# A change to a kernel

A Trainium2 kernel in Tile. Each change is traced through the code before it is run; then its result is given, and at the end why.

## The inputs

From the reference program:

~~~python
D_MODEL = 1024
BATCH = 1
SEQ = 256
DEPTH = 2
N_A_LAYERS = DEPTH // 2
N_B_LAYERS = DEPTH - N_A_LAYERS
N_DENSE = (DEPTH + 1) // 2
N_MOE = DEPTH // 2
CONV_K = 31
N_HEADS = 16
HEAD_DIM = D_MODEL // N_HEADS
MOBA_BLOCK = 256
MOBA_TOPK = 3
Q_CHUNK = 32
D_FF = ((8 * D_MODEL // 3 + 255) // 256) * 256
N_EXPERTS = 8
TOP_K_EXPERTS = 2
D_FF_EXPERT = 7 * D_MODEL // 2
ALPHA = (2.0 * DEPTH) ** 0.25
BETA = (8.0 * DEPTH) ** -0.25
LN_EPS = 1e-5
NEG_INF = -1e30
ADA_INIT = 0.5
kernel_name = "yoco_conformer_moba_deepnorm_moe"
_drawn_inputs = setup_inputs
def setup_inputs(seed: int = 0) -> dict:
    key = jax.random.key(seed)
    ks = jax.random.split(key, 32)
    D = D_MODEL
    def nrm(k, shape, std):
        return jax.random.normal(k, shape, dtype=jnp.float32) * std
    return {
        "x": nrm(ks[0], (BATCH, SEQ, D), 1.0),
        "c": nrm(ks[1], (BATCH, D), 1.0),
        "ada_w": nrm(ks[2], (DEPTH, D, 6 * D), ADA_INIT * D ** -0.5),
        "ada_b": nrm(ks[3], (DEPTH, 6 * D), 0.01),
        "ln_g": 1.0 + nrm(ks[4], (DEPTH, 2, D), 0.05),
        "ln_b": nrm(ks[5], (DEPTH, 2, D), 0.01),
        "conv_in_w": nrm(ks[6], (N_A_LAYERS, D, 2 * D), D ** -0.5),
        "conv_in_b": nrm(ks[7], (N_A_LAYERS, 2 * D), 0.01),
        "conv_dw_w": nrm(ks[8], (N_A_LAYERS, CONV_K, D), CONV_K ** -0.5),
        "conv_dw_b": nrm(ks[9], (N_A_LAYERS, D), 0.01),
        "conv_norm_g": 1.0 + nrm(ks[10], (N_A_LAYERS, D), 0.05),
        "conv_norm_b": nrm(ks[11], (N_A_LAYERS, D), 0.01),
        "conv_out_w": nrm(ks[12], (N_A_LAYERS, D, D), BETA * D ** -0.5),
        "conv_out_b": nrm(ks[13], (N_A_LAYERS, D), 0.01),
        "kv_ada_w": nrm(ks[14], (D, 2 * D), ADA_INIT * D ** -0.5),
        "kv_ada_b": nrm(ks[15], (2 * D,), 0.01),
        "w_kv": nrm(ks[16], (D, 2 * D), D ** -0.5),
        "w_q": nrm(ks[17], (N_B_LAYERS, D, D), D ** -0.5),
        "w_o": nrm(ks[18], (N_B_LAYERS, D, D), BETA * D ** -0.5),
        "ffn_w13": nrm(ks[19], (N_DENSE, D, 2 * D_FF), D ** -0.5),
        "ffn_w2": nrm(ks[20], (N_DENSE, D_FF, D), BETA * D_FF ** -0.5),
        "router_w": nrm(ks[21], (N_MOE, D, N_EXPERTS), D ** -0.5),
        "router_b": nrm(ks[22], (N_MOE, N_EXPERTS), 0.01),
        "moe_w13": nrm(ks[23], (N_MOE, N_EXPERTS, D, 2 * D_FF_EXPERT), D ** -0.5),
        "moe_w2": nrm(ks[24], (N_MOE, N_EXPERTS, D_FF_EXPERT, D), BETA * D_FF_EXPERT ** -0.5),
    }
def setup_inputs(seed=0):
    import zlib
    import numpy as np
    out = dict(_drawn_inputs(seed))
    spreads = {}
    factors = {'ada_b': 3.382,
     'conv_in_b': 5.185,
     'conv_dw_b': 4.795,
     'conv_norm_g': 2.732,
     'conv_norm_b': 20.804,
     'conv_out_b': 3.24,
     'kv_ada_b': 5.922,
     'router_b': 3.058}
    for name, (base, spread) in spreads.items():
        noise = np.random.default_rng([zlib.crc32(name.encode()), seed]).standard_normal(out[name].shape)
        drawn = base * np.exp(spread * noise) if base else spread * noise
        out[name] = jnp.asarray(drawn.astype(out[name].dtype))
    for name, factor in factors.items():
        out[name] = (out[name] * factor).astype(out[name].dtype)
    return out
~~~

## The kernel

This version passes the check below. Parts that the changes do not touch are left out, as marked.

~~~python
import math
from contextlib import ExitStack
import numpy as np
import concourse.bass as bass
import concourse.tile as tile
from concourse import mybir
from concourse.masks import make_identity
from concourse._compat import with_exitstack
F32 = mybir.dt.float32
F32R = mybir.dt.float32r
I32 = mybir.dt.int32
U32 = mybir.dt.uint32
AF = mybir.ActivationFunctionType
ALU = mybir.AluOpType
AX = mybir.AxisListType
P = 128
D = 1024
KB = D // P
S = 256
NT = S // P
CK = 31
H = 16
DH = 64
FF = 2816
NE = 8
FE = 3584
CAP = 128
ALPHA = (2.0 * 2) ** 0.25
EPS = 1e-5
SLOPES = [2.0 ** (-8.0 * (h + 1) / H) for h in range(H)]
MASKED = 2.56e32
_INS = ["x", "c", "ada_w", "ada_b", "ln_g", "ln_b", "conv_in_w", "conv_in_b", "conv_dw_w", "conv_dw_b",
        "conv_norm_g", "conv_norm_b", "conv_out_w", "conv_out_b", "kv_ada_w", "kv_ada_b", "w_kv", "w_q",
        "w_o", "ffn_w13", "ffn_w2", "router_w", "router_b", "moe_w13", "moe_w2"]
CONV_VECTOR = (((0, 0, CK), (2, 0, CK)), ((4, 0, CK), (5, 16, CK)))
CONV_POOL = ((1, 0, CK), (3, 0, CK), (5, 0, 16))
CONV_TENSOR = (6, 7)
@with_exitstack
def build(ctx: ExitStack, tc: tile.TileContext, a: dict, dbg: dict | None = None):
    nc = tc.nc
    cpool = ctx.enter_context(tc.tile_pool(name="cpool", bufs=1))
    wraw = ctx.enter_context(tc.tile_pool(name="wraw", bufs=6))
    wsp = ctx.enter_context(tc.tile_pool(name="wsp", bufs=3))
    act = ctx.enter_context(tc.tile_pool(name="act", bufs=1))
    tmp = ctx.enter_context(tc.tile_pool(name="tmp", bufs=2))
    small = ctx.enter_context(tc.tile_pool(name="small", bufs=2))
    psum = ctx.enter_context(tc.tile_pool(name="psum", bufs=4, space=bass.MemoryType.PSUM))
    def dump(name, ap):
        if dbg is not None and name in dbg:
            nc.sync.dma_start(dbg[name], ap)
    def after(*ins):
        stack = ExitStack()
        for i in ins:
            stack.enter_context(tc.issue_after(i.ins))
        return stack
    def mmps(name):
        return psum.tile([P, 512], F32, tag="mm", name=name, bufs=3)
    def accps(name):
        return psum.tile([P, 512], F32, tag="acc", name=name)
    def sideps(name):
        return psum.tile([P, 512], F32, tag="side", name=name, bufs=1)
    crows = small.tile([KB, P], F32, tag="crows", name="crows", bufs=1)
    nc.sync.dma_start(crows[:], a["c"][0].rearrange("(k p) -> k p", p=P))
    ident = cpool.tile([P, P], F32, name="ident")
    make_identity(nc, ident)
    ones = cpool.tile([P, P], F32, name="ones")
    nc.gpsimd.memset(ones[:], 1.0)
    ps = mmps("ps_c")
    nc.tensor.transpose(ps[:, :KB], crows[:], ident[:KB, :KB])
    cact = cpool.tile([P, KB], F32, name="cact")
    nc.scalar.activation(cact[:], ps[:, :KB], AF.Sigmoid)
    nc.vector.tensor_tensor(cact[:], cact[:], ps[:, :KB], op=ALU.mult)
    crep = cpool.tile([P, KB, 32], F32, name="crep")
    nc.vector.tensor_copy(crep[:], cact[:, :, None].to_broadcast([P, KB, 32]))
    C_IN_B, C_DW_B, C_NG, C_NB, C_LNG, C_LNB = 0, 16, 24, 32, 40, 72
    xtm = act.tile([P, NT, D], F32, tag="xtm", name="xtm")
    def columns():
        nc.sync.dma_start(xtm[:], a["x"][0].rearrange("(t p) d -> p t d", p=P))
        rows = tmp.tile([104, P], F32, tag="h32", name="rows")
# ... lines 80 to 86 left out
        dwrows = tmp.tile([124, 2, P], F32, tag="g32", name="dwrows")
        nc.sync.dma_start(dwrows[:], a["conv_dw_w"][0].rearrange("j (k p) -> (j k) p", p=P)
                            .rearrange("(u r) p -> r u p", u=2))
        cols = cpool.tile([P, 104], F32, name="cols")
        ps = mmps("ps_cols")
        nc.tensor.transpose(ps[:, :104], rows[:], ident[:104, :104])
        nc.vector.tensor_copy(cols[:], ps[:, :104])
        dwT = cpool.tile([P, CK * KB], F32, name="dwT")
        ps = mmps("ps_dw")
        for u in range(2):
            nc.tensor.transpose(ps[:, u * 124:(u + 1) * 124], dwrows[:, u, :], ident[:124, :124])
        nc.vector.tensor_copy(dwT[:], ps[:, :248])
        xT = act.tile([P, KB, S], F32, tag="big0", name="xT")
        for q in range(KB // 2):
            ps = mmps(f"x_tr{q}")
            for j in range(2):
                for t in range(NT):
                    k = 2 * q + j
                    nc.tensor.transpose(ps[:, j * S + t * P:j * S + (t + 1) * P], xtm[:, t, k * P:(k + 1) * P], ident[:])
            nc.scalar.activation(xT[:, 2 * q:2 * q + 2, :].rearrange("p k s -> p (k s)"), ps[:], AF.Copy)
        return cols, dwT, xT
    spare = {"e2_0_256": ("cd", 4), "eu0_1024_0": ("cd", 4), "eu0_1024_1": ("xtm", 1)}
    def load(src, shape, name):
        if name in spare:
            tag, bufs = spare.pop(name)
            t = act.tile([P] + list(shape), F32, tag=tag, name=name, bufs=bufs)
        else:
            t = wraw.tile([P] + list(shape), F32, tag="raw", name=name)
        nc.sync.dma_start(t[:], src)
        return t
    last_split, last_mm, last_norm = [], [], []
    def split(raw, shape, name, spare=False):
        if spare:
            hi, lo = [act.tile([P] + list(shape), F32R, tag="cd", name=f"{name}_{u}", bufs=4) for u in "hl"]
        else:
            hi = wsp.tile([P] + list(shape), F32R, tag="whi", name=name + "_h")
            lo = wsp.tile([P] + list(shape), F32R, tag="wlo", name=name + "_l")
        ia = nc.scalar.activation(hi[:], raw[:], AF.Copy)
        iv = nc.vector.tensor_tensor(lo[:], raw[:], hi[:].bitcast(F32), op=ALU.subtract)
        last_split[:] = [ia, iv]
        return hi, lo
    def wtile(src, shape, name, spare=False):
        return split(load(src, shape, name), shape, name, spare)
    def mm3(out, l, r, start, stop):
        (lh, ll), (rh, rl) = l, r
        nc.tensor.matmul(out, lh, rh, start=start, stop=False)
        nc.tensor.matmul(out, ll, rh, start=False, stop=False)
        return nc.tensor.matmul(out, lh, rl, start=False, stop=stop)
    class Ada:
        def __init__(self, w, b, name):
            self.w, self.b, self.name, self.k, self.raw = w, b, name, [0, 0], {}
            self.ps = sideps(name + "_ps")
        def fetch(self, h, n=KB // 2):
            for q in range(self.k[h], min(KB // 2, self.k[h] + n)):
                if (h, q) not in self.raw:
                    self.raw[h, q] = load(self.w[q * 2 * P:(q + 1) * 2 * P, h * D:(h + 1) * D]
                                          .rearrange("(j p) n -> p j n", p=P), [2, D], f"{self.name}_w{h}{q}")
        def step(self, h, n=KB // 2):
            self.fetch(h, n)
            for q in range(self.k[h], min(KB // 2, self.k[h] + n)):
                raw = self.raw.pop((h, q))
                for j in range(2):
                    for g in range(4):
                        nc.tensor.matmul(self.ps[32 * g:32 * g + 32, h * 256:(h + 1) * 256], crep[:, 2 * q + j, :],
                                         raw[:, j, g * 256:(g + 1) * 256], start=(q == 0 and j == 0),
                                         stop=(q == KB // 2 - 1 and j == 1))
            self.k[h] = min(KB // 2, self.k[h] + n)
        def done(self, h):
            self.step(h)
            bias = tmp.tile([P, 256], F32, tag="adab", name=f"{self.name}_b{h}", bufs=2)
            nc.sync.dma_start(bias[:], self.b[h * D:(h + 1) * D].rearrange("(g n) -> g n", g=4)[:, None, :]
                              .to_broadcast([4, 32, 256]))
            e = small.tile([P, 256], F32, tag="adae", name=f"{self.name}_e{h}", bufs=2)
            nc.vector.tensor_tensor(e[:], self.ps[:, h * 256:(h + 1) * 256], bias[:], op=ALU.add)
            return e
    def ada_cols(e, name):
        c = small.tile([P, KB], F32, tag="adac", name=name + "_c", bufs=9)
        ps = mmps(name + "_tr")
        for m in range(2):
            nc.tensor.transpose(ps[:, m * P:(m + 1) * P], e[:, m * P:(m + 1) * P], ident[:])
        nc.vector.tensor_copy(c[:].rearrange("p (g m) -> p g m", g=4),
                              ps[:, :2 * P].rearrange("p (m g r) -> p g m r", m=2, g=4)[:, :, :, 0])
        return c
    def row_parts(e, name):
        for g in range(4):
            ps = mmps(f"{name}_ps{g}")
            gs = slice(32 * g, 32 * g + 1)
            nc.tensor.matmul(ps[:, :256], ones[gs, :], e[gs, :], start=True, stop=True)
            yield slice(g * 256, (g + 1) * 256), ps[:, :256]
    def gate_row(e, name):
        r = act.tile([P, D], F32, tag="grow", name=name, bufs=1)
        for sl, ps in row_parts(e, name):
            nc.scalar.activation(r[:, sl], ps, AF.Copy, bias=1.0)
        return r
    def row_bcast(src, name, tag="row", bufs=2):
        r = act.tile([P, D], F32, tag=tag, name=name, bufs=bufs)
        nc.sync.dma_start(r[:], src[None, :].to_broadcast([P, D]))
        return r
    def affine(sc, sh, ln, name):
        A = small.tile([P, KB], F32, tag="affA", name=name + "_A", bufs=4)
        B = small.tile([P, KB], F32, tag="affB", name=name + "_B", bufs=4)
        if ln is None:
            nc.vector.tensor_scalar(A[:], sc, 1.0, None, op0=ALU.add)
            nc.vector.tensor_copy(B[:], sh)
        else:
            g = cols[:, C_LNG + 8 * ln:C_LNG + 8 * ln + 8]
            b = cols[:, C_LNB + 8 * ln:C_LNB + 8 * ln + 8]
            nc.vector.scalar_tensor_tensor(A[:], sc, 1.0, g, op0=ALU.add, op1=ALU.mult)
            nc.vector.scalar_tensor_tensor(B[:], sc, 1.0, b, op0=ALU.add, op1=ALU.mult)
            nc.vector.tensor_tensor(B[:], B[:], sh, op=ALU.add)
        return A, B
    def pair8(name, tag, shape=(KB, S)):
        n = {"ab": 2, "cd": 4}[tag]
        return [act.tile([P] + list(shape), F32R, tag=tag, name=f"{name}_{u}", bufs=n) for u in "hl"]
    def to_dmajor(src, name):
        pss = [accps(f"{name}_tr{q}") for q in range(KB // 2)]
        for t in range(NT):
            for q in range(KB // 2):
                for j in range(2):
                    k = 2 * q + j
                    tr = nc.tensor.transpose(pss[q][:, j * S + t * P:j * S + (t + 1) * P],
                                             src[:, t, k * P:(k + 1) * P], ident[:])
        last_mm[:] = [tr]
        return pss
    def modulate(pss, aff, name, tag):
        (A, B), (hh, hl) = aff, pair8(name, tag)
        for q, ps in enumerate(pss):
            h32 = tmp.tile([P, 2, S], F32, tag="h32", name=f"{name}_f{q}")
            ks = slice(2 * q, 2 * q + 2)
            for j in range(2):
                k = 2 * q + j
                la = nc.scalar.activation(h32[:, j, :], ps[:, j * S:(j + 1) * S], AF.Identity,
                                          scale=A[:, k:k + 1], bias=B[:, k:k + 1])
            nc.vector.tensor_copy(hh[:, ks, :], h32[:])
            lv = nc.vector.tensor_tensor(hl[:, ks, :], h32[:], hh[:, ks, :].bitcast(F32), op=ALU.subtract)
        return (hh, hl), (la, lv)
    def rstd_of(var, name, n=1):
        w = small.tile([P, 3, n], F32, tag=f"lnw{n}", name=name + "_w")
        v, t, r = w[:, 0], w[:, 1], w[:, 2]
        nc.vector.tensor_scalar(v, var, EPS, None, op0=ALU.add)
        nc.vector.tensor_scalar(t.bitcast(I32), v.bitcast(I32), 1, None, op0=ALU.arith_shift_right)
        nc.vector.tensor_scalar(r.bitcast(I32), t.bitcast(I32), -1, 0x5F3759DF, op0=ALU.mult, op1=ALU.add)
        nc.vector.tensor_scalar(v, v, -0.5, None, op0=ALU.mult)
        for _ in range(3):
            if n == 1:
                nc.vector.scalar_tensor_tensor(t, r, v, r, op0=ALU.mult, op1=ALU.mult)
            else:
                nc.vector.tensor_tensor(t, r, r, op=ALU.mult)
                nc.vector.tensor_tensor(t, t, v, op=ALU.mult)
            nc.vector.scalar_tensor_tensor(r, t, 1.5, r, op0=ALU.add, op1=ALU.mult)
        return r
    def post_ln(acc, G, XB, name):
        xhat = XB if acc is None else act.tile([P, NT, D], F32, tag="big0", name=name)
        for t in range(NT):
            st = small.tile([P, 2, 6], F32, tag="bnst", name=f"{name}_st{t}")
            for n in range(2):
                sl = slice(n * 512, (n + 1) * 512)
                if acc is not None:
                    nc.vector.tensor_tensor(xhat[:, t, sl], acc[t][n][:], G[:, sl], op=ALU.mult)
                    nc.vector.tensor_tensor(xhat[:, t, sl], xhat[:, t, sl], XB[:, t, sl], op=ALU.add)
                nc.vector.bn_stats(st[:, n, :], xhat[:, t, sl])
            mv = small.tile([P, 2], F32, tag="bnmv", name=f"{name}_mv{t}")
            nc.vector.bn_aggr(mv[:], st[:])
            r = rstd_of(mv[:, 1:2], f"{name}_{t}")
            last_norm[:] = [nc.vector.tensor_scalar(xhat[:, t, :], xhat[:, t, :], mv[:, 0:1], r, op0=ALU.subtract,
                                                    op1=ALU.mult)]
        return xhat
    def ln_rows(ln):
        l, i = divmod(ln, 2)
        return row_bcast(a["ln_g"][l, i], f"lng{ln}"), row_bcast(a["ln_b"][l, i], f"lnb{ln}")
    def next_xb(xhat, rows, name):
        xb = act.tile([P, NT, D], F32, tag="xtm", name=name)
        g, b = rows
        for t in range(NT):
            for n in range(2):
                ns = slice(n * 512, (n + 1) * 512)
                nc.vector.scalar_tensor_tensor(xb[:, t, ns], xhat[:, t, ns], ALPHA, g[:, ns], op0=ALU.mult,
                                               op1=ALU.mult)
        for t in range(NT):
            for n in range(2):
                ns = slice(n * 512, (n + 1) * 512)
                nc.vector.scalar_tensor_tensor(xb[:, t, ns], b[:, ns], ALPHA, xb[:, t, ns], op0=ALU.mult, op1=ALU.add)
        return xb
    def rows_tm(acc, tiles, nrows):
        for t in range(NT):
            ts = slice(t * P, (t + 1) * P)
            for n in range(2):
                cs = slice(n * 512, (n + 1) * 512)
                for r0, (gh, gl, b0), (wh, wl) in tiles:
                    for j in range(2):
                        last_mm[:] = [mm3(acc[t][n][:], (gh[:, b0 + j, ts], gl[:, b0 + j, ts]), (wh[:, j, cs], wl[:, j, cs]),
                            r0 + j * P == 0, r0 + j * P == nrows - P)]
    def row_tile(w, r0, name, spare=False):
        return wtile(w[r0:r0 + 2 * P, :].rearrange("(k p) n -> p k n", p=P), [2, D], f"{name}{r0}", spare)
    def proj_tm(hT, w, name, behind=()):
        acc = [[accps(f"{name}_a{t}{n}") for n in range(2)] for t in range(NT)]
        tiles = [(q * 2 * P, (hT[0], hT[1], 2 * q), w[q] if isinstance(w, list) else row_tile(w, q * 2 * P, name))
                 for q in range(KB // 2)]
        for i, part in enumerate((tiles[:1], tiles[1:2], tiles[2:])):
            with after(*behind[i:i + 1]):
                rows_tm(acc, part, D)
        return acc
    def coltile(w, c0, width, q, name):
        n = 2048 // width
        return wtile(w[q * n * P:(q + 1) * n * P, c0:c0 + width].rearrange("(k p) n -> p k n", p=P), [n, width],
                     f"{name}_{q}")
    def colchunk(w, c0, width, name, lead=()):
        return list(lead) + [coltile(w, c0, width, q, name) for q in range(len(lead), KB * width // 2048)]
    def dmajor(ps, tiles, hT):
        k0 = 0
        for wh, wl in tiles:
            n = wh.shape[1]
            for f in range(2 * len(ps)):
                out = ps[f // 2][:, f % 2 * S:(f % 2 + 1) * S]
                fs = slice(f * P, (f + 1) * P)
                for k in range(n):
                    mm3(out, (wh[:, k, fs], wl[:, k, fs]), (hT[0][:, k0 + k, :], hT[1][:, k0 + k, :]),
                        k0 + k == 0 and f % 2 == 0, k0 + k == KB - 1 and f % 2 == 1)
            k0 += n
    aw, ab = a["ada_w"], a["ada_b"]
    def ada_group(l, g, name):
        return Ada(aw[l, :, g * 2048:(g + 1) * 2048], ab[l, g * 2048:(g + 1) * 2048], name)
# ... lines 309 to 313 left out
    def tap_w(i, j):
        return dwT[:, j * KB + i:j * KB + i + 1]
    def conv_diag(i, u):
        dgs[i, u] = act.tile([P, 16, P], F32, tag="cd", name=f"dg{i}_{u}", bufs=4)
        for j in range(16 * u, min(CK, 16 * u + 16)):
            nc.scalar.activation(dgs[i, u][:, j % 16, :], ident[:], AF.Copy, scale=tap_w(i, j))
# ... lines 320 to 323 left out
    A, B = affine(c00c[:], c00h[:], None, "aff0")
    hT = pair8("h0", "ab")
    for q in range(KB // 2):
        ks = slice(2 * q, 2 * q + 2)
# ... lines 328 to 331 left out
    U = act.tile([P, KB, S + CK - 1], F32, tag="big0", name="U")
    nc.gpsimd.memset(U[:, :, 0:CK - 1], 0.0)
    dw = act.tile([P, KB, S], F32, tag="cd", name="dw", bufs=4)
    win = a["conv_in_w"][0]
    def conv_vector(grp):
        dst, ps = {}, [accps(f"cvv{i}") for i, _, _ in grp]
        for u, (i, j0, j1) in enumerate(grp):
            dst[i] = dw[:, i, :] if j0 == 0 else tmp.tile([P, S], F32, tag="g32", name=f"cp{i}")[:]
# ... lines 340 to 350 left out
    def conv_pool(i, j0, j1):
        nc.scalar.activation(dw[:, i, :], U[:, i, j0:j0 + S], AF.Identity, scale=tap_w(i, j0),
                             bias=cols[:, C_DW_B + i:C_DW_B + i + 1])
        for b0 in range(j0 + 1, j1, 4):
            pr = tmp.tile([P, 4, S], F32, tag="gm", name=f"pr{i}_{b0}")
            for j in range(b0, min(j1, b0 + 4)):
                nc.scalar.activation(pr[:, j - b0, :], U[:, i, j:j + S], AF.Copy, scale=tap_w(i, j))
                nc.gpsimd.tensor_tensor(dw[:, i, :], dw[:, i, :], pr[:, j - b0, :], op=ALU.add)
    def conv_tensor(i):
        ps = mmps(f"cv{i}")
        for j in range(CK):
            nc.tensor.matmul(ps[:, :S], dgs[i, j // 16][:, j % 16, :], U[:, i, j:j + S], start=(j == 0),
                             stop=(j == CK - 1))
        nc.scalar.activation(dw[:, i, :], ps[:, :S], AF.Identity, bias=cols[:, C_DW_B + i:C_DW_B + i + 1])
    for ch in range(4):
        wg = colchunk(win, D + ch * 256, 256, f"cig{ch}")
        ps = mmps(f"cgp{ch}")
        sg = tmp.tile([P, 2, S], F32, tag="h32", name=f"sg{ch}")
# ... lines 369 to 374 left out
        ps = mmps(f"cap{ch}")
        dmajor([ps], wa, hT)
        for j in range(2):
            i = ch * 2 + j
            nc.vector.scalar_tensor_tensor(U[:, i, CK - 1:], ps[:, j * S:(j + 1) * S],
                                           cols[:, C_IN_B + i:C_IN_B + i + 1], sg[:, j, :],
                                           op0=ALU.add, op1=ALU.mult)
    for i, j0, j1 in CONV_POOL:
        conv_pool(i, j0, j1)
    parts = {}
    for grp in CONV_VECTOR:
        parts.update(conv_vector(grp))
    bout = row_bcast(a["conv_out_b"][0], "bout")
    e01 = ada_group(0, 1, "e01")
    e01.step(0)
    conv_tensor(CONV_TENSOR[0])
    conv_diag(CONV_TENSOR[1], 1)
    conv_tensor(CONV_TENSOR[1])
    G01 = gate_row(e01.done(0), "G01")
    c01h = ada_cols(e01.done(1), "c01h")
    for i, j0, j1 in (p for grp in CONV_VECTOR for p in grp):
        if j0:
            nc.vector.tensor_tensor(dw[:, i, :], dw[:, i, :], parts[i], op=ALU.add)
    nc.vector.tensor_tensor(bout[:], bout[:], G01[:], op=ALU.mult)
    nc.vector.scalar_tensor_tensor(xtm[:], xtm[:], ALPHA, bout[:, None, :].to_broadcast([P, NT, D]),
                                   op0=ALU.mult, op1=ALU.add)
    lnr = ln_rows(0)
    dump("U", U[:, :, CK - 1:])
    dump("dw", dw[:])
    wout = [row_tile(a["conv_out_w"][0], q * 2 * P, "cout", q == 3) for q in range(KB // 2)]
    bst = small.tile([P, NT, KB // 2, 6], F32, tag="cnst", name="cn_st", bufs=1)
    for i, k0 in enumerate((0, 2, 4, 6)):
        ps = mmps(f"cn_tr{k0}")
        for t in range(NT):
            for j in range(2):
                nc.tensor.transpose(ps[:, t * S + j * P:t * S + (j + 1) * P], dw[:, k0 + j, t * P:(t + 1) * P], ident[:])
        for t in range(NT):
            nc.vector.bn_stats(bst[:, t, i, :], ps[:, t * S:(t + 1) * S])
    mv = small.tile([P, NT, 2], F32, tag="cnmv", name="cn_mv", bufs=1)
    for t in range(NT):
        nc.vector.bn_aggr(mv[:, t, :], bst[:, t])
    rn = small.tile([P, 2, NT], F32, tag="cnrn", name="cn_rn", bufs=1)
    rc = rstd_of(mv[:, :, 1], "cn", n=NT)
    dgm = tmp.tile([P, 2 * NT, P], F32, tag="g32", name="cn_dg")
    for t in range(NT):
        nc.vector.tensor_scalar(dgm[:, t, :], ident[:], rc[:, t:t + 1], None, op0=ALU.mult)
    nc.vector.scalar_tensor_tensor(rn[:, 0, :], mv[:, :, 0], -1.0, rc, op0=ALU.mult, op1=ALU.mult)
    for t in range(NT):
        nc.vector.tensor_scalar(dgm[:, NT + t, :], ident[:], rn[:, 0, t:t + 1], None, op0=ALU.mult)
    e02 = ada_group(0, 2, "e02")
    c02c = ada_cols(e02.done(0), "c02c")
    psr = accps("cn_rows")
    for u in range(2):
        rows = nc.tensor.matmul(psr[:, u * S:(u + 1) * S], ones[:],
                                dgm[:, u * NT:(u + 1) * NT, :].rearrange("p t c -> p (t c)"), start=True, stop=True)
    zh, zl = pair8("z", "ab")
    for q in range(KB // 2):
        ks = slice(2 * q, 2 * q + 2)
        for u, op in enumerate((ALU.mult, ALU.add)):
            nc.vector.tensor_tensor(dw[:, ks, :], dw[:, ks, :],
                                    psr[:, None, u * S:(u + 1) * S].to_broadcast([P, 2, S]), op=op)
        z32 = tmp.tile([P, 2, S], F32, tag="h32", name=f"z{q}")
        for j in range(2):
            k = 2 * q + j
            nc.scalar.activation(z32[:, j, :], dw[:, k, :], AF.Silu, scale=cols[:, C_NG + k:C_NG + k + 1],
                                 bias=cols[:, C_NB + k:C_NB + k + 1])
        nc.scalar.activation(zh[:, ks, :], z32[:], AF.Copy)
        nc.vector.tensor_tensor(zl[:, ks, :], z32[:], zh[:, ks, :].bitcast(F32), op=ALU.subtract)
    acc = proj_tm((zh, zl), wout, "cout")
    w13, w2 = a["ffn_w13"][0], a["ffn_w2"][0]
    lead = [coltile(w13, 0, 512, 0, "fa0")]
    with after(*last_mm):
        G02e = e02.done(1)
    xh0 = post_ln(acc, G01, xtm, "xh0")
    dump("xh0", xh0[:])
    hT, last = modulate(to_dmajor(xh0, "x1"), affine(c02c[:], c01h[:], 0, "aff1"), "h1", "ab")
    G02 = gate_row(G02e, "G02")
    ekv = Ada(a["kv_ada_w"], a["kv_ada_b"], "ekv")
    acc = [[accps(f"ff_a{t}{n}") for n in range(2)] for t in range(NT)]
    def ffn_up(c0, width, lead=()):
        nb = width // P
        gt = act.tile([P, 2, nb, S], F32R, tag="cd", name=f"gt{c0}", bufs=4)
        gh, gl = gt[:, 0], gt[:, 1]
        ss = []
        wa = colchunk(w13, c0, width, f"fa{c0}", lead)
        pss = [mmps(f"fap{c0}_{q}") for q in range(nb // 2)]
        dmajor(pss, wa, hT)
        for q, ps in enumerate(pss):
            ss.append(tmp.tile([P, 512], F32, tag="h32", name=f"s{c0}_{q}"))
            nc.scalar.activation(ss[q][:], ps[:], AF.Silu)
        wb = colchunk(w13, FF + c0, width, f"fb{c0}")
        pss = [mmps(f"fbp{c0}_{q}") for q in range(nb // 2)]
        dmajor(pss, wb, hT)
        for q, ps in enumerate(pss):
            g = tmp.tile([P, 512], F32, tag="g32", name=f"g{c0}_{q}")
            nc.vector.tensor_tensor(g[:], ss[q][:], ps[:], op=ALU.mult)
            ghq = gh[:, 2 * q:2 * q + 2, :].rearrange("p k s -> p (k s)")
            nc.scalar.activation(ghq, g[:], AF.Copy)
            nc.vector.tensor_tensor(gl[:, 2 * q:2 * q + 2, :].rearrange("p k s -> p (k s)"), g[:],
                                    ghq.bitcast(F32), op=ALU.subtract)
        return [(c0 + 2 * q * P, (gh, gl, 2 * q)) for q in range(nb // 2)]
    def ffn_down(parts):
        rows_tm(acc, [(r0, b0, row_tile(w2, r0, "f2_")) for r0, b0 in parts], FF)
    pend = []
    for i, c0 in enumerate(range(0, FF, 512)):
        if i == 0:
            with after(*last):
                nxt = ffn_up(c0, 512, lead)
            with after(last_split[1]):
                xb = next_xb(xh0, lnr, "xb1")
            lnr = ln_rows(1)
        else:
            nxt = ffn_up(c0, min(512, FF - c0))
        if i < 2:
            ekv.step(i)
        if i == 2:
            ckvh, ckvc = [ada_cols(ekv.done(h), f"ckv{h}") for h in range(2)]
            e10 = ada_group(1, 0, "e10")
        if i in (3, 4):
            e10.step(i - 3)
        if i == 4:
            c10h, c10c = [ada_cols(e10.done(h), f"c10{h}") for h in range(2)]
            e11 = ada_group(1, 1, "e11")
        while len(pend) > 1:
            ffn_down([pend.pop(0)])
        pend += nxt
    while len(pend) > 2:
        ffn_down([pend.pop(0)])
    ffn_down(pend)
    wkv, wq, wo = a["w_kv"], a["w_q"][0], a["w_o"][0]
    lead = [coltile(wq, 0, 512, 0, "qk0q")]
    e11.fetch(0)
    e11.fetch(1)
    with after(*last_mm):
        e11.step(0)
# ... lines 510 to 512 left out
    pss = to_dmajor(xh1, "x2")
    with after(*last_mm):
        e11.step(1)
    hq, last = modulate(pss, aq, "hq", "cd")
    with after(*last):
        lead.append(coltile(wq, 0, 512, 1, "qk0q"))
    hkv, last = modulate(pss, akv, "hkv", "ab")
    qT = act.tile([P, KB, S], F32, tag="big0", name="qT")
    kT = act.tile([P, KB, S], F32, tag="cd", name="kT", bufs=4)
    V = act.tile([P, NT, D], F32, tag="cd", name="V", bufs=4)
# ... lines 523 to 538 left out
    SP = [(0, P), (P, P + S)]
    dist = act.tile([P, P + S], F32, tag="dist", name="dist")
# ... lines 541 to 546 left out
    def scores(hb, bank):
        sc = act.tile([P, 2, P + S], F32, tag="cd", name=f"sc{hb}", bufs=4)
        mx = small.tile([P, NT, 2], F32, tag="mx", name=f"mx{hb}")
        sm = small.tile([P, NT, 2], F32, tag="sm", name=f"sm{hb}")
# ... lines 551 to 577 left out
    for hb in range(KB):
        sc = scs.pop(hb)
        pso = mmps(f"pso{hb}")
        PT = tmp.tile([P, 2, S + P], F32, tag="gm", name=f"PT{hb}")
# ... lines 582 to 599 left out
    sel = cpool.tile([P, NE], F32, name="sel")
# ... lines 601 to 603 left out
    rw = act.tile([P, KB, 32], F32, tag="dist", name="rw")
    nc.gpsimd.memset(rw[:], 0.0)
    nc.sync.dma_start(rw[:, :, :NE], a["router_w"][0].rearrange("(k p) e -> p k e", p=P))
    rb = act.tile([P, NE], F32, tag="rb", name="rb")
    nc.sync.dma_start(rb[:], a["router_b"][0][None, :].to_broadcast([P, NE]))
    ioe = small.tile([P, CAP], F32, tag="ioe", name="ioe", bufs=1)
    nc.gpsimd.iota(ioe[:], pattern=[[1, CAP]], base=0, channel_multiplier=0, allow_small_or_imprecise_dtypes=True)
    tri = cpool.tile([P, P], F32, name="tri")
# ... lines 612 to 617 left out
    pss = to_dmajor(xh2, "x3")
    A, B = affine(c12c[:], c11h[:], 2, "aff3")
    psl = mmps("logits")
    for q, ps in enumerate(pss):
        h32 = tmp.tile([P, 2, S], F32, tag="h32", name=f"r_f{q}")
# ... lines 623 to 632 left out
    lgT = tmp.tile([P, S], F32, tag="g32", name="lgT")
# ... lines 634 to 642 left out
    lg = small.tile([P, NT, NE], F32, tag="lg", name="lg", bufs=1)
# ... lines 644 to 646 left out
    top = small.tile([P, NT, 8], F32, tag="top", name="top", bufs=1)
    tix = small.tile([P, NT, 8], U32, tag="tix", name="tix", bufs=1)
# ... lines 649 to 651 left out
    tif = small.tile([P, NT, 2], F32, tag="tif", name="tif", bufs=1)
    nc.vector.tensor_copy(tif[:], tix[:, :, 0:2])
    pick = small.tile([P, NT, 2, NE], F32, tag="pick", name="pick", bufs=1)
    nc.vector.tensor_tensor(pick[:], ioe[:, None, None, :NE].to_broadcast([P, NT, 2, NE]),
                            tif[:, :, :, None].to_broadcast([P, NT, 2, NE]), op=ALU.is_equal)
    M = small.tile([P, NT, NE], F32, tag="M", name="M", bufs=1)
# ... lines 658 to 662 left out
    m1 = small.tile([P, NT, NE], F32, tag="m1", name="m1", bufs=1)
    nc.vector.tensor_scalar(m1[:], M[:], -4096.0, 4096.0, op0=ALU.mult, op1=ALU.add)
    pos = small.tile([P, NT, NE], F32, tag="pos", name="pos", bufs=1)
    last_pos = nc.vector.tensor_tensor(pos[:], m1[:], psp[:, 0:2 * NE].rearrange("p (t e) -> p t e", t=NT), op=ALU.add)
    pos2 = small.tile([P, NT, NE], F32, tag="pos2", name="pos2", bufs=1)
    gates = small.tile([P, NT, NE], F32, tag="gates", name="gates", bufs=1)
    cmi = small.tile([P, 1], I32, tag="cmi", name="cmi", bufs=1)
    w01 = small.tile([P, 2, NT], F32, tag="w01", name="w01", bufs=1)
    nc.vector.tensor_tensor(w01[:, 1, :], top[:, :, 1], top[:, :, 0], op=ALU.subtract)
    nc.scalar.activation(w01[:, 1, :], w01[:, 1, :], AF.Exp)
    def route_rest():
# ... lines 674 to 684 left out
        cmax = small.tile([P, 1], F32, tag="cmax", name="cmax", bufs=1)
        nc.vector.tensor_reduce(cmax[:], psn[:, 0:NE], axis=AX.X, op=ALU.max)
        nc.vector.tensor_copy(cmi[:], cmax[:])
    class Gather:
        def __init__(self, e0, n, posx, name):
            self.n, self.name = n, name
            self.oneh = tmp.tile([P, NT, n, CAP], F32R, tag="oneh", name=name + "_P", bufs=1)
            for t in range(NT):
                for i in range(n):
                    self.last = nc.vector.tensor_scalar(self.oneh[:, t, i, :], ioe[:], posx[:, t, e0 + i:e0 + i + 1],
                                                        None, op0=ALU.is_equal)
            self.xe = [act.tile([P, 2, KB, CAP], F32R, tag="cd", name=f"{name}_x{i}", bufs=4) for i in range(n)]
            self.pt = [act.tile([P, S], F32R, tag="pt", name=f"{name}_pt{i}", bufs=4) for i in range(n)]
        def block(self, k, bank=mmps):
# ... lines 699 to 705 left out
            x32 = tmp.tile([P, n, CAP], F32, tag="h32", name=f"{self.name}_f{k}")
# ... lines 707 to 713 left out
        def transposes(self):
            for i in range(self.n):
                ps = sideps(f"{self.name}_pt{i}")
                for t in range(NT):
                    nc.tensor.transpose(ps[:, t * P:(t + 1) * P], self.oneh[:, t, i, :].bitcast(F32), ident[:])
                nc.scalar.activation(self.pt[i][:], ps[:, :S], AF.Copy)
        def result(self):
            return [(x[:, 0], x[:, 1], p) for x, p in zip(self.xe, self.pt)]
    def exp_up(e, j, xe, lead=()):
        w = a["moe_w13"][0, e]
        ps = []
        for c0 in (j * 512, FE + j * 512):
            wt = colchunk(w, c0, 512, f"eu{e}_{c0}", lead)
            lead = ()
            ps.append(mmps(f"eup{e}_{c0}"))
            for k in range(KB):
                wh, wl = wt[k // 4]
                last_mm[:] = [mm3(ps[-1][:], (xe[0][:, k, :], xe[1][:, k, :]), (wh[:, k % 4, :], wl[:, k % 4, :]), k == 0,
                                   k == KB - 1)]
        pa, pb = ps
        s = tmp.tile([P, 512], F32, tag="h32", name=f"es{e}_{j}")
        g = tmp.tile([P, 512], F32, tag="g32", name=f"eg{e}_{j}")
        nc.scalar.activation(s[:], pa[:], AF.Silu)
        nc.vector.tensor_tensor(g[:], s[:], pb[:], op=ALU.mult)
        pt = sideps(f"ept{e}_{j}")
        for m in range(4):
            nc.tensor.transpose(pt[:, m * P:(m + 1) * P], g[:, m * P:(m + 1) * P], ident[:])
        gt = tmp.tile([P, 2, 4, CAP], F32R, tag="gm", name=f"egt{e}_{j}")
        gh, gl = gt[:, 0], gt[:, 1]
        ghf = gh.rearrange("p m c -> p (m c)")
        nc.scalar.activation(ghf, pt[:], AF.Copy)
        nc.vector.tensor_tensor(gl.rearrange("p m c -> p (m c)"), pt[:], ghf.bitcast(F32), op=ALU.subtract)
        return e, j, gh, gl
    oacc = {}
    def exp_down(e, j, gh, gl):
        if j == 0:
            oacc[e] = [accps(f"eo{e}_{n}") for n in range(2)]
        o = oacc[e]
        w = a["moe_w2"][0, e]
        for q in range(2):
            r0 = j * 512 + q * 256
            wh, wl = wtile(w[r0:r0 + 256, :].rearrange("(k p) n -> p k n", p=P), [2, D], f"e2_{e}_{r0}")
            for jj in range(2):
                m = 2 * q + jj
                for n in range(2):
                    ns = slice(n * 512, (n + 1) * 512)
                    mm3(o[n][:], (gh[:, m, :], gl[:, m, :]), (wh[:, jj, ns], wl[:, jj, ns]),
                        j == 0 and m == 0, j == FE // 512 - 1 and m == 3)
    def weigh(e):
        o = oacc.pop(e)
        om = act.tile([P, 2, 2, 512], F32R, tag="big0", name=f"om{e}")
        for n in range(2):
            ns = slice(n * 512, (n + 1) * 512)
            og = tmp.tile([P, 512], F32, tag="g32", name=f"og{e}_{n}")
            nc.vector.tensor_tensor(og[:], o[n][:], G12[:, ns], op=ALU.mult)
            nc.scalar.activation(om[:, n, 0, :], og[:], AF.Copy)
            nc.vector.tensor_tensor(om[:, n, 1, :], og[:], om[:, n, 0, :].bitcast(F32), op=ALU.subtract)
        return om
    def combine(e, om, pt, n):
        ns = slice(n * 512, (n + 1) * 512)
        for t in range(NT):
            ps = mmps(f"cb{e}_{n}{t}")
            nc.tensor.matmul(ps[:], pt[:, t * P:(t + 1) * P], om[:, n, 0, :], start=True, stop=False)
            nc.tensor.matmul(ps[:], pt[:, t * P:(t + 1) * P], om[:, n, 1, :], start=False, stop=True)
            nc.vector.scalar_tensor_tensor(xb[:, t, ns], ps[:], gates[:, t, e:e + 1], xb[:, t, ns],
                                           op0=ALU.mult, op1=ALU.add)
    def experts(posx, name, lead=None, first=None, fin=None):
        gat = Gather(0, 2, posx, f"{name}0")
        hot = gat.last
        for k in range(KB):
            gat.block(k, accps)
        xes = gat.result()
        pend = None
        for e in range(NE):
            for j in range(FE // 512):
                if first is not None and e == 0 and 1 <= j < 4:
                    first[j - 1]()
                if e == j == 0 and first is not None:
                    with after(hot):
                        lead.append(coltile(a["moe_w13"][0, 0], 0, 512, 1, "eu0_0"))
                    with after(gat.last):
                        nxt = exp_up(e, j, xes[e], lead)
                    with after(gat.last, *last_mm):
                        gat.transposes()
                else:
                    nxt = exp_up(e, j, xes[e])
                    if e == j == 0:
                        gat.transposes()
                if e > 0 and j in (2, 3):
                    combine(e - 1, om, xes[e - 1][2], j - 2)
                if pend is not None:
                    exp_down(*pend)
                if e > 0 and j == 0:
                    om = weigh(e - 1)
                pend = nxt
                if e % 2 and e < NE - 1:
                    if j == 1:
                        gat = Gather(e + 1, 2, posx, f"{name}{e + 1}")
                    elif 2 <= j < 6:
                        gat.block(2 * j - 4)
                        gat.block(2 * j - 3)
                    elif j == 6:
                        gat.transposes()
                        xes += gat.result()
                if e == NE - 1 and j == 0 and fin is not None:
                    fin()
        exp_down(*pend)
        om = weigh(NE - 1)
        for n in range(2):
            combine(NE - 1, om, xes[NE - 1][2], n)
    fin = []
    def fin_rows():
        fin.append(row_bcast(a["ln_g"][1, 1], "fin_g"))
        fin.append(row_bcast(a["ln_b"][1, 1], "fin_b"))
    G12 = None
    def gate2():
        nonlocal G12
        G12 = gate_row(e12.done(1), "G12")
    def resid():
        nonlocal xb
        xb = next_xb(xh2, lnr, "xb3")
    experts(pos, "g", lead, (route_rest, gate2, resid), fin_rows)
    nmax = nc.values_load(cmi[0:1, 0:1], min_val=0, max_val=S)
    with tc.If(nmax > CAP):
        experts(pos2, "v")
    xo = post_ln(None, None, xb, "xo")
    g, b = fin
    for t in range(NT):
        nc.vector.tensor_tensor(xo[:, t, :], xo[:, t, :], g[:], op=ALU.mult)
        nc.vector.tensor_tensor(xo[:, t, :], xo[:, t, :], b[:], op=ALU.add)
        nc.sync.dma_start(a["out"][0, t * P:(t + 1) * P, :], xo[:, t, :])
def kernel(**inputs):
    import numpy as _np
    import concourse.bacc as _bacc
    import concourse.tile as _tile
    from concourse import mybir as _mybir
    from concourse.bass_utils import run_bass_kernel_spmd as _run
    nc = _bacc.Bacc("TRN2", target_bir_lowering=False, num_devices=1)
    arrays, args = {}, {}
    for name in _INS:
        v = _np.ascontiguousarray(inputs[name])
        arrays[f"in_{name}_dram"] = v
        args[name] = nc.dram_tensor(f"in_{name}_dram", v.shape, _mybir.dt.from_np(v.dtype), kind="ExternalInput").ap()
    args["out"] = nc.dram_tensor("out_0_dram", (1, S, D), F32, kind="ExternalOutput").ap()
    with _tile.TileContext(nc, schedule_with_timeline_sim=True) as tc:
        build(tc, args)
    r = _run(nc, [arrays], core_ids=[0])
    return r.results[0]["out_0_dram"]
~~~

## The check

Each version is built for the chip and then run in the instruction-level simulator with its race detector on. The run must end, and the outputs must be finite and agree with the reference within bounds. A version can fail by a data race, a semaphore race, a deadlock, NaN or inf, wrong values, a read of memory that it has not written, or a refusal by the build. The simulator fills memory that was never written with NaN and refuses most reads of bytes that still belong to an earlier tile. Tile gives a tile its slot at its first write; tiles of one tag take their slots in the order in which the code first writes them, while other ready work may be reordered; a deadlock over slots is found when the kernel is built.

## Change 1, to the kernel above

~~~diff
--- before.py
+++ after.py
@@ -32,8 +32,8 @@
 _INS = ["x", "c", "ada_w", "ada_b", "ln_g", "ln_b", "conv_in_w", "conv_in_b", "conv_dw_w", "conv_dw_b",
         "conv_norm_g", "conv_norm_b", "conv_out_w", "conv_out_b", "kv_ada_w", "kv_ada_b", "w_kv", "w_q",
         "w_o", "ffn_w13", "ffn_w2", "router_w", "router_b", "moe_w13", "moe_w2"]
-CONV_VECTOR = (((0, 0, CK), (2, 0, CK)), ((4, 0, CK), (5, 16, CK)))
-CONV_POOL = ((1, 0, CK), (3, 0, CK), (5, 0, 16))
+CONV_VECTOR = (((0, 0, CK), (2, 0, CK)), ((4, 0, CK), (5, 18, CK)))
+CONV_POOL = ((1, 0, CK), (3, 0, CK), (5, 0, 18))
 CONV_TENSOR = (6, 7)
 @with_exitstack
 def build(ctx: ExitStack, tc: tile.TileContext, a: dict, dbg: dict | None = None):
@@ -114,7 +114,7 @@
             t = wraw.tile([P] + list(shape), F32, tag="raw", name=name)
         nc.sync.dma_start(t[:], src)
         return t
-    last_split, last_mm, last_norm = [], [], []
+    last_split, last_mm, last_norm, last_gt = [], [], [], []
     def split(raw, shape, name, spare=False):
         if spare:
             hi, lo = [act.tile([P] + list(shape), F32R, tag="cd", name=f"{name}_{u}", bufs=4) for u in "hl"]
@@ -220,21 +220,22 @@
             nc.vector.tensor_copy(hh[:, ks, :], h32[:])
             lv = nc.vector.tensor_tensor(hl[:, ks, :], h32[:], hh[:, ks, :].bitcast(F32), op=ALU.subtract)
         return (hh, hl), (la, lv)
-    def rstd_of(var, name, n=1):
+    def rstd_of(var, name, n=1, out=None):
         w = small.tile([P, 3, n], F32, tag=f"lnw{n}", name=name + "_w")
         v, t, r = w[:, 0], w[:, 1], w[:, 2]
         nc.vector.tensor_scalar(v, var, EPS, None, op0=ALU.add)
         nc.vector.tensor_scalar(t.bitcast(I32), v.bitcast(I32), 1, None, op0=ALU.arith_shift_right)
         nc.vector.tensor_scalar(r.bitcast(I32), t.bitcast(I32), -1, 0x5F3759DF, op0=ALU.mult, op1=ALU.add)
         nc.vector.tensor_scalar(v, v, -0.5, None, op0=ALU.mult)
-        for _ in range(3):
+        for i in range(3):
             if n == 1:
                 nc.vector.scalar_tensor_tensor(t, r, v, r, op0=ALU.mult, op1=ALU.mult)
             else:
                 nc.vector.tensor_tensor(t, r, r, op=ALU.mult)
                 nc.vector.tensor_tensor(t, t, v, op=ALU.mult)
-            nc.vector.scalar_tensor_tensor(r, t, 1.5, r, op0=ALU.add, op1=ALU.mult)
-        return r
+            to = r if out is None or i < 2 else out
+            nc.vector.scalar_tensor_tensor(to, t, 1.5, r, op0=ALU.add, op1=ALU.mult)
+        return to
     def post_ln(acc, G, XB, name):
         xhat = XB if acc is None else act.tile([P, NT, D], F32, tag="big0", name=name)
         for t in range(NT):
@@ -395,9 +396,6 @@
     for i, j0, j1 in (p for grp in CONV_VECTOR for p in grp):
         if j0:
             nc.vector.tensor_tensor(dw[:, i, :], dw[:, i, :], parts[i], op=ALU.add)
-    nc.vector.tensor_tensor(bout[:], bout[:], G01[:], op=ALU.mult)
-    nc.vector.scalar_tensor_tensor(xtm[:], xtm[:], ALPHA, bout[:, None, :].to_broadcast([P, NT, D]),
-                                   op0=ALU.mult, op1=ALU.add)
     lnr = ln_rows(0)
     dump("U", U[:, :, CK - 1:])
     dump("dw", dw[:])
@@ -407,7 +405,7 @@
         ps = mmps(f"cn_tr{k0}")
         for t in range(NT):
             for j in range(2):
-                nc.tensor.transpose(ps[:, t * S + j * P:t * S + (j + 1) * P], dw[:, k0 + j, t * P:(t + 1) * P], ident[:])
+                tr = nc.tensor.transpose(ps[:, t * S + j * P:t * S + (j + 1) * P], dw[:, k0 + j, t * P:(t + 1) * P], ident[:])
         for t in range(NT):
             nc.vector.bn_stats(bst[:, t, i, :], ps[:, t * S:(t + 1) * S])
     mv = small.tile([P, NT, 2], F32, tag="cnmv", name="cn_mv", bufs=1)
@@ -422,11 +420,15 @@
     for t in range(NT):
         nc.vector.tensor_scalar(dgm[:, NT + t, :], ident[:], rn[:, 0, t:t + 1], None, op0=ALU.mult)
     e02 = ada_group(0, 2, "e02")
-    c02c = ada_cols(e02.done(0), "c02c")
+    with after(tr):
+        e02.step(0)
+    e02.fetch(1)
     psr = accps("cn_rows")
     for u in range(2):
         rows = nc.tensor.matmul(psr[:, u * S:(u + 1) * S], ones[:],
                                 dgm[:, u * NT:(u + 1) * NT, :].rearrange("p t c -> p (t c)"), start=True, stop=True)
+    with after(rows):
+        e02.step(1, 1)
     zh, zl = pair8("z", "ab")
     for q in range(KB // 2):
         ks = slice(2 * q, 2 * q + 2)
@@ -439,17 +441,27 @@
             nc.scalar.activation(z32[:, j, :], dw[:, k, :], AF.Silu, scale=cols[:, C_NG + k:C_NG + k + 1],
                                  bias=cols[:, C_NB + k:C_NB + k + 1])
         nc.scalar.activation(zh[:, ks, :], z32[:], AF.Copy)
-        nc.vector.tensor_tensor(zl[:, ks, :], z32[:], zh[:, ks, :].bitcast(F32), op=ALU.subtract)
+        lz = nc.vector.tensor_tensor(zl[:, ks, :], z32[:], zh[:, ks, :].bitcast(F32), op=ALU.subtract)
+    with after(lz):
+        nc.vector.tensor_tensor(bout[:], bout[:], G01[:], op=ALU.mult)
+        for t in range(NT):
+            nc.vector.scalar_tensor_tensor(xtm[:, t, :], xtm[:, t, :], ALPHA, bout[:], op0=ALU.mult, op1=ALU.add)
     acc = proj_tm((zh, zl), wout, "cout")
     w13, w2 = a["ffn_w13"][0], a["ffn_w2"][0]
     lead = [coltile(w13, 0, 512, 0, "fa0")]
+    with after(lz):
+        c02c = ada_cols(e02.done(0), "c02c")
     with after(*last_mm):
+        e02.step(1)
         G02e = e02.done(1)
+    ekv = Ada(a["kv_ada_w"], a["kv_ada_b"], "ekv")
+    ekv.fetch(0, 3)
     xh0 = post_ln(acc, G01, xtm, "xh0")
     dump("xh0", xh0[:])
-    hT, last = modulate(to_dmajor(xh0, "x1"), affine(c02c[:], c01h[:], 0, "aff1"), "h1", "ab")
-    G02 = gate_row(G02e, "G02")
-    ekv = Ada(a["kv_ada_w"], a["kv_ada_b"], "ekv")
+    pss = to_dmajor(xh0, "x1")
+    with after(*last_mm):
+        ekv.step(0, 3)
+    hT, last = modulate(pss, affine(c02c[:], c01h[:], 0, "aff1"), "h1", "ab")
     acc = [[accps(f"ff_a{t}{n}") for n in range(2)] for t in range(NT)]
     def ffn_up(c0, width, lead=()):
         nb = width // P
@@ -478,13 +490,15 @@
     pend = []
     for i, c0 in enumerate(range(0, FF, 512)):
         if i == 0:
-            with after(*last):
+            with after(last[1]):
                 nxt = ffn_up(c0, 512, lead)
             with after(last_split[1]):
                 xb = next_xb(xh0, lnr, "xb1")
             lnr = ln_rows(1)
         else:
             nxt = ffn_up(c0, min(512, FF - c0))
+        if i == 0:
+            G02 = gate_row(G02e, "G02")
         if i < 2:
             ekv.step(i)
         if i == 2:
@@ -741,8 +755,9 @@
         gt = tmp.tile([P, 2, 4, CAP], F32R, tag="gm", name=f"egt{e}_{j}")
         gh, gl = gt[:, 0], gt[:, 1]
         ghf = gh.rearrange("p m c -> p (m c)")
-        nc.scalar.activation(ghf, pt[:], AF.Copy)
-        nc.vector.tensor_tensor(gl.rearrange("p m c -> p (m c)"), pt[:], ghf.bitcast(F32), op=ALU.subtract)
+        ia = nc.scalar.activation(ghf, pt[:], AF.Copy)
+        iv = nc.vector.tensor_tensor(gl.rearrange("p m c -> p (m c)"), pt[:], ghf.bitcast(F32), op=ALU.subtract)
+        last_gt[:] = [ia, iv]
         return e, j, gh, gl
     oacc = {}
     def exp_down(e, j, gh, gl):
@@ -750,6 +765,25 @@
             oacc[e] = [accps(f"eo{e}_{n}") for n in range(2)]
         o = oacc[e]
         w = a["moe_w2"][0, e]
+        if e == NE - 1 and j == FE // 512 - 1:
+            for n in range(2):
+                src = w[j * 512:(j + 1) * 512, n * 512:(n + 1) * 512].rearrange("(k p) n -> p k n", p=P)
+                parts = [(0, 4)] if n == 0 else [(0, 2), (2, 4)]
+                name = f"e2_{e}_last{n}"
+                raw = wraw.tile([P, 4, 512], F32, tag="raw", name=name)
+                hi = wsp.tile([P, 4, 512], F32R, tag="whi", name=name + "_h")
+                lo = wsp.tile([P, 4, 512], F32R, tag="wlo", name=name + "_l")
+                for k0, k1 in parts:
+                    nc.sync.dma_start(raw[:, k0:k1], src[:, k0:k1])
+                for k0, k1 in parts:
+                    with after(*last_gt[1 - n:]):
+                        nc.scalar.activation(hi[:, k0:k1], raw[:, k0:k1], AF.Copy)
+                        nc.vector.tensor_tensor(lo[:, k0:k1], raw[:, k0:k1], hi[:, k0:k1].bitcast(F32),
+                                                op=ALU.subtract)
+                for u, (x, y) in enumerate(((gh, hi), (gl, hi), (gh, lo))):
+                    for m in range(4):
+                        nc.tensor.matmul(o[n][:], x[:, m, :], y[:, m, :], start=False, stop=u == 2 and m == 3)
+            return
         for q in range(2):
             r0 = j * 512 + q * 256
             wh, wl = wtile(w[r0:r0 + 256, :].rearrange("(k p) n -> p k n", p=P), [2, D], f"e2_{e}_{r0}")
@@ -775,8 +809,20 @@
             ps = mmps(f"cb{e}_{n}{t}")
             nc.tensor.matmul(ps[:], pt[:, t * P:(t + 1) * P], om[:, n, 0, :], start=True, stop=False)
             nc.tensor.matmul(ps[:], pt[:, t * P:(t + 1) * P], om[:, n, 1, :], start=False, stop=True)
-            nc.vector.scalar_tensor_tensor(xb[:, t, ns], ps[:], gates[:, t, e:e + 1], xb[:, t, ns],
-                                           op0=ALU.mult, op1=ALU.add)
+            onto(e, ps, t, ns)
+    def onto(e, ps, t, ns):
+        nc.vector.scalar_tensor_tensor(xb[:, t, ns], ps[:], gates[:, t, e:e + 1], xb[:, t, ns], op0=ALU.mult,
+                                       op1=ALU.add)
+    def finish(e, pt):
+        o = oacc.pop(e)
+        for n in range(2):
+            ns = slice(n * 512, (n + 1) * 512)
+            og = tmp.tile([P, 512], F32, tag="g32", name=f"og{e}_{n}")
+            nc.vector.tensor_tensor(og[:], o[n][:], G12[:, ns], op=ALU.mult)
+            for t in range(NT):
+                ps = mmps(f"cb{e}_{n}{t}")
+                nc.tensor.matmul(ps[:], pt[:, t * P:(t + 1) * P].bitcast(F32), og[:], start=True, stop=True)
+                onto(e, ps, t, ns)
     def experts(posx, name, lead=None, first=None, fin=None):
         gat = Gather(0, 2, posx, f"{name}0")
         hot = gat.last
@@ -799,12 +845,15 @@
                     nxt = exp_up(e, j, xes[e])
                     if e == j == 0:
                         gat.transposes()
-                if e > 0 and j in (2, 3):
+                if e > 0 and j in (2, 3) and first is not None:
                     combine(e - 1, om, xes[e - 1][2], j - 2)
                 if pend is not None:
                     exp_down(*pend)
                 if e > 0 and j == 0:
-                    om = weigh(e - 1)
+                    if first is not None:
+                        om = weigh(e - 1)
+                    else:
+                        finish(e - 1, xes[e - 1][2])
                 pend = nxt
                 if e % 2 and e < NE - 1:
                     if j == 1:
@@ -818,9 +867,7 @@
                 if e == NE - 1 and j == 0 and fin is not None:
                     fin()
         exp_down(*pend)
-        om = weigh(NE - 1)
-        for n in range(2):
-            combine(NE - 1, om, xes[NE - 1][2], n)
+        finish(NE - 1, xes[NE - 1][2])
     fin = []
     def fin_rows():
         fin.append(row_bcast(a["ln_g"][1, 1], "fin_g"))
@@ -833,15 +880,33 @@
         nonlocal xb
         xb = next_xb(xh2, lnr, "xb3")
     experts(pos, "g", lead, (route_rest, gate2, resid), fin_rows)
+    g, b = fin
+    mvf = small.tile([P, NT, 2], F32, tag="mvf", name="mvf", bufs=1)
+    rf = small.tile([P, NT], F32, tag="rf", name="rf", bufs=1)
+    xo = act.tile([P, NT, D], F32, tag="big0", name="xo")
+    def final_norm(name):
+        for t in range(NT):
+            st = small.tile([P, 2, 6], F32, tag="bnst", name=f"{name}_st{t}")
+            for n in range(2):
+                nc.vector.bn_stats(st[:, n, :], xb[:, t, n * 512:(n + 1) * 512])
+            nc.vector.bn_aggr(mvf[:, t, :], st[:])
+        rstd_of(mvf[:, :, 1], name, NT, rf[:])
+        for t in range(NT):
+            for n in range(2):
+                ns = slice(n * 512, (n + 1) * 512)
+                nc.vector.scalar_tensor_tensor(xo[:, t, ns], xb[:, t, ns], mvf[:, t, 0:1], g[:, ns], op0=ALU.subtract,
+                                               op1=ALU.mult)
+    final_norm("xo")
     nmax = nc.values_load(cmi[0:1, 0:1], min_val=0, max_val=S)
     with tc.If(nmax > CAP):
         experts(pos2, "v")
-    xo = post_ln(None, None, xb, "xo")
-    g, b = fin
+        final_norm("xov")
     for t in range(NT):
-        nc.vector.tensor_tensor(xo[:, t, :], xo[:, t, :], g[:], op=ALU.mult)
-        nc.vector.tensor_tensor(xo[:, t, :], xo[:, t, :], b[:], op=ALU.add)
-        nc.sync.dma_start(a["out"][0, t * P:(t + 1) * P, :], xo[:, t, :])
+        for n in range(2):
+            ns = slice(n * 512, (n + 1) * 512)
+            nc.vector.scalar_tensor_tensor(xo[:, t, ns], xo[:, t, ns], rf[:, t:t + 1], b[:, ns], op0=ALU.mult,
+                                           op1=ALU.add)
+            nc.sync.dma_start(a["out"][0, t * P:(t + 1) * P, ns], xo[:, t, ns])
 def kernel(**inputs):
     import numpy as _np
     import concourse.bacc as _bacc
~~~

### Trace

1. The hunks, in order:
   - The boundary of convolution channel block 5 moves from tap 16 to tap 18.
   - `last_gt` is added.
   - `rstd_of` gains `out`.
   - The `bout`/`xtm` update moves behind `lz` and is split per `t`.
   - `tr` is captured. `e02` is split into `step(0)`, `fetch(1)`, `step(1, 1)`, then `done(0)` and `step(1)` (tags raw, side, adab, adae, mm).
   - `ekv` is created and partly stepped early. `G02` moves into the loop's first trip, and the `after` there takes only `last[1]`.
   - `exp_down` gets a special last tile (raw, whi, wlo).
   - `finish` replaces `weigh`/`combine` at the last expert and throughout the second pass (g32, mm, pt).
   - `final_norm` writes `mvf`, `rf` and `xo` (big0) before the `If` and again inside it. The output goes out in halves.

2. Taps. Pool starts with tap 0 plus bias, then blocks `range(1, 18, 4)` = 1, 5, 9, 13, 17. The last holds only j = 17, and `pr` index 0 is written before it is read. Pool covers 0..17 and the vector tuple covers 18..30, so 18 + 13 = 31. `if j0:` still adds `parts[5]`. `conv_vector` is partly left out, so how it walks 13 taps instead of 15 is not visible.

3. `rstd_of`. On the third trip `to = out`, which computes `(t + 1.5) * r` into `rf[:]`, shape [P, 2], matching t and r for n = NT. With `out=None`, `to` is `r` on every trip, so other callers get the same value.

4. Does the later use of `bout` lock the "row" ring (2 slots)? The order is bout, lng0, lnb0. lnb0 needs bout's slot, whose last reader now comes after `lz`. `lz` needs zh, z32, dw, psr and `dgm`; none of these needs lnb0, which `next_xb` reads much later. The lnb0 load stands before the `wout` and e02 loads in the code, but those belong to tag raw, and nothing here fixes an order between the two tags. Ready work of another tag may go first, so no cycle closes. `xtm` is complete before `post_ln` reads it as XB, and each half has shape [P, 1024] like `bout[:]`.

5. The raw ring (6 slots) runs: four wout, e02 w00..w03, w10..w13, fa0, ekv w00..w02, then the FFN tiles. w00..w03 are freed by `step(0)` behind `tr`; w10 by `step(1, 1)` behind `rows`; w11..w13 by `step(1)` behind the last cout matmul. That matmul needs only zh, zl and wout, all loaded earlier. fa0's raw is freed by its split, whose whi slot waits for the first wout tile, freed by `proj_tm`. The ekv tiles are freed after the x1 transposes, which need `xh0`. Every wait points at older work.

6. Does the index bookkeeping repeat or skip a block? For e02 h = 1, `step(1, 1)` pops q = 0 and sets k = 1; `step(1)` does q = 1..3, stop on q = 3, j = 1; `done(1)` then has an empty range. For ekv, `step(0, 3)` does q = 0..2; at i = 0 `step(0)` fetches and does q = 3 with start false. Each block is used once.

7. PSUM side bank. h = 0 (columns 0..255) finishes before h = 1 starts with `start=True`. The Trainium skill's PSUM page says that such a start clears written-bits over the bank's quadrants but not data, so `done(0)` still reads h = 0 correctly afterwards, and no further h = 0 matmul accumulates. The vector read and the h = 1 matmuls share a bank; Tile's bank tracking orders two engines there. `ekv.ps` is first written after e02's last read frees the single slot; e02's reads do not depend on ekv.

8. Edges. `after(tr)`, `after(rows)`, `after(lz)` and `after(*last_mm)` all name instructions already traced, and affect only work on the same engine that follows. `after(last[1])` drops the scalar-engine edge; the data dependencies on hT remain. G02e lives in an adae slot (2) until `gate_row`; the next adae writer is ekv at i = 2, later in code. "grow" (1 slot) waits for G01, last read in `post_ln` of xh0 and the bout product, both independent of G02.

9. Last expert tile, e = 7, j = 6: rows 3072..3583. `raw` is [128, 4, 512], 8192 bytes per partition, equal to [2, 1024]. Row 128k + p lands in `raw[p, k]`, matching `gh[:, m, :]` with m = k. For n = 0 one DMA fills k = 0..3; for n = 1 two DMAs fill 0..1 and 2..3, each split separately, so all four `hi`/`lo` blocks are written before being read. There are twelve matmuls per n: gh·hi, gl·hi, gh·lo, the same three products as `mm3`. `start=False` continues the group opened at j = 0, and stop falls on the last. `last_gt` comes from `exp_up(7, 6)`, the latest traced: [iv] for n = 0 and [ia, iv] for n = 1.

10. `finish`. `pt` bitcast to F32 against F32 `og`: both operands share a dtype, and the output is [128, 512], one bank. `og` is G12 times the accumulator, written in full before use, and `onto` applies the gate as before. In the second pass `finish(e - 1)` comes after the `exp_down` of that expert's j = 6 and before new "acc" tiles at j = 1. For e = 1, 3 and 5 the pt slots for e + 1 and e + 2 are written later, at j = 6.

11. Who holds big0 when `xo` is written? In the first pass the last holder is om6, whose reads end at e = 7, j = 3; the last `finish` uses no big0. Inside the `If`, `first is None`, so `weigh` is never called and nothing takes `xo`'s slot while it is live. That closes the most dangerous overlap.

12. Final norm: `(x - mean) * g`, then `* rstd + b` equals the former `(x - mean) * rstd * g + b`. `mvf[:, t, 0:1]` and `rf[:, t:t + 1]` are [P, 1] scalars. If the branch runs, xb is updated and mvf, xo and rf are fully rewritten; otherwise the first values stand. fin_g and fin_b keep their two row slots, as no row tile is taken in the branch. Each half is written before its DMA, and the four DMAs cover disjoint output. The new tiles add 24 bytes of payload per partition.

13. No fault follows from the printed lines. The riskiest new access is `xo` in big0 held across the `If`, closed by the `finish` branch for `first is None`. The remaining doubt is the unseen body of `conv_vector` and the delayed release of `bout`. A pass is expected.

Verdict before the run: it passes the check (chance of passing: 86 in 100).

### Result

The version passed the check.

## Why change 1 passed

A near version deadlocked:

~~~text
DeadlockException: Deadlock detected!
Tile v4_P_15592 (needed by I-15593, InstTensorScalarPtr from kernel.py::708) is waiting for a slot of tag 'oneh' of pool 'tmp' (bufs=1); all of that tag's slots are held by v2_P_13725.
Tile om0_13592 (needed by I-13595, InstActivation from kernel.py::802) is waiting for a slot of tag 'big0' of pool 'act' (bufs=1); all of that tag's slots are held by xo_12503.
Tile eg1_1_13676 (needed by I-13678, InstTensorTensor from kernel.py::751) is waiting for a slot of tag 'g32' of pool 'tmp' (bufs=2); all of that tag's slots are held by og0_0_13593, og0_1_13597.
[cut]
~~~

From that version to this one (the hunks that bear on the fault; 2 others are left out):

~~~diff
--- before.py
+++ after.py
@@ -813,4 +814,14 @@
         nc.vector.scalar_tensor_tensor(xb[:, t, ns], ps[:], gates[:, t, e:e + 1], xb[:, t, ns], op0=ALU.mult,
                                        op1=ALU.add)
+    def finish(e, pt):
+        o = oacc.pop(e)
+        for n in range(2):
+            ns = slice(n * 512, (n + 1) * 512)
+            og = tmp.tile([P, 512], F32, tag="g32", name=f"og{e}_{n}")
+            nc.vector.tensor_tensor(og[:], o[n][:], G12[:, ns], op=ALU.mult)
+            for t in range(NT):
+                ps = mmps(f"cb{e}_{n}{t}")
+                nc.tensor.matmul(ps[:], pt[:, t * P:(t + 1) * P].bitcast(F32), og[:], start=True, stop=True)
+                onto(e, ps, t, ns)
     def experts(posx, name, lead=None, first=None, fin=None):
         gat = Gather(0, 2, posx, f"{name}0")
@@ -835,10 +846,13 @@
                     if e == j == 0:
                         gat.transposes()
-                if e > 0 and j in (2, 3):
+                if e > 0 and j in (2, 3) and first is not None:
                     combine(e - 1, om, xes[e - 1][2], j - 2)
                 if pend is not None:
                     exp_down(*pend)
                 if e > 0 and j == 0:
-                    om = weigh(e - 1)
+                    if first is not None:
+                        om = weigh(e - 1)
+                    else:
+                        finish(e - 1, xes[e - 1][2])
                 pend = nxt
                 if e % 2 and e < NE - 1:
~~~

The easiest place to break is `xo`. `act` has `bufs=1`, so tag "big0" has one slot. `final_norm("xo")` first writes `xo` before the `tc.If`, and the output loop after it still reads `xo`, so the slot stays held through the second expert pass. The code keeps that pass off "big0": with `first` left as None, `if first is not None:` sends it to `finish`, which puts `og` in tag "g32" and feeds it straight to the matmul, with no `om` tile. The guard on `combine` drops the use of `om` as well.

The near version called `weigh` in that pass too. Its message names the pair: `om0_13592` waits for "big0", held by `xo_12503`. `xo` can only be released by the loop behind the `If`, and the `If` cannot finish without `om0`. The other printed waits follow, likely: `og0_0_13593` and `og0_1_13597` hold "g32" because the copies into `om0` still have to read them, so `eg1_1_13676` stalls and `v2_P_13725` keeps "oneh".

The first pass still uses `weigh`; it is safe because `xo` is written only after `om6` has been read at e = 7, j = 3. The deciding rule, that a tile holds its slot until its last access, is read from the message, which shows `xo` still holding the slot; the check itself states only when a tile is given one.

On a chip. No chip run of this version is shown, and a pass in the simulator leaves that open.

The trace in hindsight. Step 11 decided it: it asked who holds big0 and closed it with the `first is None` branch, which is the line the near version lacked.

Step 5 is too narrow: "That matmul needs only zh, zl and wout". `proj_tm` also takes four "acc" tiles from four slots, one of them held by `cn_rows` until the `dw` updates have read it; those updates feed `zh` and `zl`, so no cycle closes.

The pass settles the doubts on bout's delayed release and on the unseen `conv_vector` body with 13 taps; step 2 rested on those left-out lines. Whether the test's inputs take the `If` branch is not shown; the build covers its slots either way.

To carry over. When a tile is first written before a conditional block, rewritten in it and read after it, check every other tile the block takes from the same tag: with one slot, the block cannot take any.
